# Hybrid layer step: recurrent mixing, S5 layer and two expert layers

A Trainium2 kernel in raw Bass, and a series of changes to it. Each change is traced through the code, then its result is given.

The kernel carries 520 rows (512 sequence positions and 8 samples) through a mixing layer, two expert layers and an S5 layer, with one instruction stream per engine ordered by named semaphores. Outside `experts`, PSUM is a ring of four two-bank slots. Inside `experts`, each round gives every expert up to `CAP` = 64 rows and runs 16 turns of two experts; a further round runs only if `n > r * CAP`. In a turn, rows are gathered into `XG`, transposed into `XT`, multiplied by `WGU`, gated through `SIL` and `ACTB`, transposed into `AT`, multiplied by `WD` into `ps[:, 6 + s, :]`, copied to `YE` and stored to `yd`. After the turns the gpsimd engine gathers `yd` into `YG`, and the vector engine adds it into `X`.

## The inputs

The reference program's inputs, by name, type and shape:

~~~text
x_prompt: float32 [1, 512, 1024]
x_sample: float32 [8, 1, 1024]
state_pool: float32 [1, 8, 15, 512]
state_mlstm_c: float32 [1, 8, 4, 128, 128]
state_mlstm_n: float32 [1, 8, 4, 128]
state_mlstm_m: float32 [1, 8, 4]
state_s5_re: float32 [1, 8, 64, 64]
state_s5_im: float32 [1, 8, 64, 64]
norm_mix: float32 [2, 1024]
norm_ffn: float32 [2, 1024]
norm_final: float32 [1024]
w_in_ab: float32 [1, 1024, 2568]
b_gates: float32 [1, 8]
pool_w: float32 [1, 4, 128, 128]
pool_scale: float32 [1, 512]
w_out_ab: float32 [1, 1024, 1024]
s5_lam_re: float32 [1, 64, 64]
s5_lam_im: float32 [1, 64, 64]
s5_log_step: float32 [1, 64]
s5_b_re: float32 [1, 64, 64, 16]
s5_b_im: float32 [1, 64, 64, 16]
s5_c_re: float32 [1, 64, 16, 64]
s5_c_im: float32 [1, 64, 16, 64]
s5_d: float32 [1, 1024]
w_glu: float32 [1, 1024, 2048]
moe_w_group: float32 [2, 1024, 4]
moe_b_group: float32 [2, 4]
moe_w_expert: float32 [2, 1024, 32]
moe_b_expert: float32 [2, 32]
moe_w_gate: float32 [2, 32, 1024, 256]
moe_w_up: float32 [2, 32, 1024, 256]
moe_w_down: float32 [2, 32, 256, 1024]
~~~

## The kernel

This version passes the check below. Parts that the changes do not touch are left out, as marked.

~~~python
from contextlib import ExitStack
from math import pi
import numpy as np
import concourse.bass as bass
from concourse import mybir
F32 = mybir.dt.float32
I32 = mybir.dt.int32
ALU = mybir.AluOpType
ACT = mybir.ActivationFunctionType
AX = mybir.AxisListType.X
P = 128
D = 1024
KC = D // P
SEQ = 512
NS = 8
NT = SEQ + NS
TILES = SEQ // P
ROWS = [P] * TILES + [NS]
HALF = NT // 2
H = 4
GU = 64
PAIRS = GU // 2
CW = 16
L = P // CW
NCH = SEQ // L
UC = NS + NCH + NS
SC = NCH + NS
E = 32
CAP = 64
ROUNDS = -(-NT // CAP)
EPS = 1e-6
NORM = {0: 0, 1: 1, 3: 2, 4: 3}
BIG = 1e30
KSCALE = float(P) ** -0.5
KROW = 2 * P - CW
KZERO = KROW - P
CONST = {}
# ... lines 38 to 43 left out
CONSTS = _at
def constants():
    c = np.zeros((P, CONSTS), np.float32)
    def put(name, a):
        at, n = CONST[name]
        c[:a.shape[0], at:at + n] = a.reshape(a.shape[0], n)
# ... lines 50 to 59 left out
    put("iota", np.tile(np.arange(CAP, dtype=np.float32), (P, 2)))
    put("eio", np.tile(np.arange(E, dtype=np.float32), (P, 1)))
    put("reve", np.tile(E - np.arange(E, dtype=np.float32), (P, 1)))
    put("revg", np.tile(4 - np.arange(4, dtype=np.float32), (P, 1)))
# ... lines 64 to 69 left out
    put("ramp", np.tile(np.stack([1.0 / np.minimum(2 ** (g + 1), t + 1) for g in range(4)])[None],
# ... lines 71 to 80 left out
X_AT = 0
CONST_AT = X_AT + 5 * D
GB_AT = CONST_AT + CONSTS + CONSTS % 2
WR_AT = GB_AT + D
SMALL_AT = WR_AT + 2 * (KC * 36 + 36)
STAGE_AT = SMALL_AT + 2198
ARENA = 207 * 256
class PsumRing:
    def __init__(self, jobs, full, freed):
        self.jobs, self.full, self.freed = jobs, full, freed
        self.at = {name: n for n, (name, _) in enumerate(jobs)}
        assert len(self.at) == len(jobs)
        seen, self.count = {}, []
        for _, eng in jobs:
            seen[eng] = seen.get(eng, 0) + 1
            self.count.append(seen[eng])
    def slot(self, *name):
        return self.at[name] % 4
    def wait_free(self, pe, *name):
        n = self.at[name]
        if n >= 4:
            self.wait_emptied(pe, *self.jobs[n - 4][0])
    def wait_full(self, eng, *name):
        eng.wait_ge(self.full, self.at[name] + 1)
    def wait_emptied(self, eng, *name):
        n = self.at[name]
        eng.wait_ge(self.freed[self.jobs[n][1]], self.count[n])
# ... lines 108 to 125 left out
    def router(l):
        return [((k, l, i), e) for i in range(5) for k, e in (("tr", "act"), ("lg", "dve"))] + [(("pos", l), "dve")]
# ... lines 128 to 137 left out
def bass_hybrid_step(nc, T):
    ctx = ExitStack()
    with ctx:
        sems = {}
        def sem(name):
            if name not in sems:
                sems[name] = ctx.enter_context(nc.semaphore(name))
            return sems[name]
        arena = ctx.enter_context(nc.sbuf_tensor("arena", [P, ARENA], F32))
        idx_list = ctx.enter_context(nc.sbuf_tensor("idx_list", [P, E], I32))
        idx_now = ctx.enter_context(nc.sbuf_tensor("idx_now", [P, 2], I32))
        idx_back = ctx.enter_context(nc.sbuf_tensor("idx_back", [P, 10], I32))
        most = ctx.enter_context(nc.sbuf_tensor("most", [P, 2], I32))
        ps = ctx.enter_context(nc.psum_tensor("ps", [P, 8, 512], F32))
        def place(at, *shape, parts=P, base=0):
            n = int(np.prod(shape))
            assert at + n <= ARENA
            a = arena[base:base + parts, at:at + n]
            if len(shape) == 2:
                a = a.rearrange("p (a b) -> p a b", a=shape[0])
            if len(shape) == 3:
                a = a.rearrange("p (a b c) -> p a b c", a=shape[0], b=shape[1])
            if len(shape) == 4:
                a = a.rearrange("p (a b c d) -> p a b c d", a=shape[0], b=shape[1], c=shape[2])
            return a
        def const(name, parts=P):
            at, n = CONST[name]
            return arena[0:parts, CONST_AT + at:CONST_AT + at + n]
        def spread(a, n):
            a = a.unsqueeze(len(a.shape))
            return a.broadcast_to(tuple(a.shape[:-1]) + (n,))
        def spread_mid(a, n):
            a = a.unsqueeze(1)
            return a.broadcast_to((a.shape[0], n) + tuple(a.shape[2:]))
        ident, before, ones, causal = const("ident"), const("before"), const("ones"), const("causal")
        X = place(X_AT, 5, D)
        GB = place(GB_AT, D)
        WR = [place(WR_AT + l * (KC * 36 + 36), KC, 36) for l in range(2)]
        BR = [place(WR_AT + l * (KC * 36 + 36) + KC * 36, 36) for l in range(2)]
        small_at = [SMALL_AT]
        def small(*shape, parts=P):
            at = small_at[0]
            small_at[0] += int(np.prod(shape))
            assert small_at[0] <= STAGE_AT
            return place(at, *shape, parts=parts)
        ss, var, root, rstd = small(5), small(5), small(5), small(5)
        LG = small(5, 36)
# ... lines 185 to 188 left out
        OH, PRE, POS = small(5, E), small(5, E), small(5, E)
# ... lines 190 to 192 left out
        RK, EID, QR = small(2, 5), small(2, 5), small(2, 5)
# ... lines 194 to 204 left out
        A = STAGE_AT
        def slot(*name):
            s = ring.slot(*name)
            return ps[:, 2 * s:2 * s + 2, :]
        def slot_flat(*name):
            return slot(*name).rearrange("p b n -> p (b n)")
        ring = PsumRing(jobs_of_kernel(), sem("psum_full"),
                        {"dve": sem("psum_emptied_by_dve"), "act": sem("psum_emptied_by_act")})
        def take(eng, *name):
            ring.wait_full(eng, *name)
        def give(eng, ins, *name):
            who = ring.jobs[ring.at[name]][1]
            ins.then_inc(ring.freed[who], 1)
            ring.wait_emptied(eng, *name)
        HH = place(A, 5, D)
        KB = place(A, NS * H, P)
        HT = place(A + 5120, KC, NT)
        WIN = [place(A + 9280 + 2048 * b, KC, 256) for b in range(2)]
        WG8 = place(A + 40000, KC, 8)
        WOUT = place(A + 5120, KC, D)
        Zk, Zq, Zv, Zo = (place(A + 13376 + 2080 * n, H, NT) for n in range(4))
        MIX = place(A + 13376, KC, NT)
        HM = place(A + 17536, 2, H, P)
        UE = place(A + 21696, H, 528)
        W = place(A + 23808, H, TILES, P)
        KT = place(A + 25856, TILES, H, P)
        DT = place(A + 25856, H, NT)
        V1 = place(A + 27936, TILES, H, 130)
        QT = place(A + 30016, H, SEQ)
        CN = place(A + 32064, TILES, H, 129)
        TU = [place(A + 34128 + 528 * b, 528) for b in range(2)]
        rows = [place(A + 35184 + NT * n, NT, parts=H) for n in range(8)]
        li, lf, bc_, ar, mr, wi, er, tr_ = rows
        CS = place(A + 35184, NS * H, P)
        PW = place(A + 39344, H, P)
        PB = place(A + 34128, SEQ, parts=120)
# ... lines 241 to 243 left out
        DB = place(A + 41524, NS * H)
        WGU = [place(A + 4096 * b, KC, 512) for b in range(2)]
        WD = [place(A + 8192 + 2048 * b, 2, D) for b in range(2)]
        XG = [place(A + 12288 + 512 * b, 512) for b in range(2)]
        XT = [place(A + 13312 + 512 * b, 4, P) for b in range(2)]
        SIL = [place(A + 14336 + P * b, P) for b in range(2)]
        ACTB = [place(A + 14592 + P * b, P) for b in range(2)]
        AT = [place(A + 14848 + P * b, P) for b in range(2)]
        YE = [place(A + 15104 + 512 * b, 512) for b in range(2)]
        OHR = place(A + 16128, 10, P)
        YG = place(A + 17408, 10, D)
        HB = place(A + 27648, 5, D)
        HTB = [place(A + 32768 + 1024 * b, KC, P) for b in range(2)]
        HC = place(A + 27648, 5, D)
        U = place(A, GU, UC)
        XK = place(A + 5120, L, D, parts=UC)
        RR, RI = place(A + 5120, PAIRS, NCH), place(A + 7168, PAIRS, NCH)
        HR, HI = place(A + 9216, PAIRS, SC), place(A + 11520, PAIRS, SC)
        CIN = [place(A + 5120 + 512 * n, PAIRS, CW) for n in range(4)]
        BD = [place(A + 7168 + 1024 * n, PAIRS, 2 * CW) for n in range(2)]
        KS = place(A + 9216, KC, P)
        T1, T2 = place(A + 10240, PAIRS, CW), place(A + 10752, PAIRS, CW)
        KZ = place(A + 11264, KC, KZERO)
        DSK = place(A + 12160, KC)
        VR, VI = place(A + 13824, PAIRS, L, CW), place(A + 17920, PAIRS, L, CW)
        TC, TS = place(A + 13824, PAIRS, NCH), place(A + 15872, PAIRS, NCH)
        R8, TMP = place(A + 17920, PAIRS, NCH), place(A + 19968, PAIRS, NCH)
        XR = [place(A + 19968 + 1024 * b, D, parts=UC) for b in range(2)]
        YK = place(A + 13824, L, D)
        M = place(A + 22016, PAIRS, 2, P)
        TT = place(A + 22016, GU, P)
        GR, GI = place(A + 30208, PAIRS, L + 1, CW), place(A + 34816, PAIRS, L + 1, CW)
        PWR, PWI = place(A + 39424, L + 1, PAIRS), place(A + 39424 + 288, L + 1, PAIRS)
        BBR, BBI = place(A + 40000, PAIRS, CW), place(A + 40512, PAIRS, CW)
        sp_ = [place(A + 41024 + 32 * n, PAIRS) for n in range(20)]
        H0R, H0I = place(A + 41632, PAIRS * NS), place(A + 41888, PAIRS * NS)
        SHR, SHI, SHT = (place(A + 40000 + 256 * n, PAIRS, NS) for n in range(3))
        HEND = place(A + 39424, 2, PAIRS)
        YT = place(A, KC, NT)
        WGL = [place(A + 22016 + 8192 * ch, KC, D) for ch in range(2)]
        SIG = [place(A + 5120 + 512 * b, 512) for b in range(2)]
        GT = [place(A + 6144 + 512 * b, 512) for b in range(2)]
        def y_views(q, b):
            return (YK[0:SC, :, q * P:(q + 1) * P].rearrange("p l (j b c) -> p b j l c", b=2, c=CW)[:, b],
                    slot("y", q)[0:SC, b, :].rearrange("p (j l c) -> p j l c", j=4, l=L))
# ... lines 289 to 293 left out
        def tile_rows(a, i):
            return a[0:ROWS[i], i, :]
        @block.sync
        def _(sp):
            def load(dst, src, name):
                sp.dma_start(dst, src).then_inc(sem(name), 16)
# ... lines 300 to 332 left out
            load(DB, sdd.rearrange("n h -> (n h)").partition_broadcast(P), "kb_in")
            sp.wait_ge(sem("kb_used"), 1)
            load(KB, sdq.rearrange("n (h k) -> (n h) k", h=H).partition_broadcast(P), "qb_in")
            sp.wait_ge(sem("cs_ready"), 1)
            sp.dma_start(T["c_s"], CS).then_inc(sem("stored"), 16)
            sp.wait_ge(sem("us_ready"), 1)
            sp.dma_start(T["pool_p"], UE[:, :, 528 - 15:528]).then_inc(sem("stored"), 16)
            sp.dma_start(T["pool_us"], us).then_inc(sem("stored"), 16)
            sp.wait_ge(sem("cn_ready"), 1)
            sp.dma_start(T["cn_p"], CN[:, TILES - 1]).then_inc(sem("stored"), 16)
            sp.dma_start(T["m_p"], mrun[:, TILES:TILES + 1]).then_inc(sem("stored"), 16)
            def experts(l):
                def turns(r):
                    with sp.Fori(0, E // 2) as k:
                        t = k + 16 * r
                        for s in range(2):
                            sp.wait_ge(sem(f"gu_done_{l}"), 2 * t)
                            e = 2 * k + s
                            sp.dma_start(WGU[s], T["w_gu"][l][bass.ds(e, 1)].rearrange("e p k n -> p (e k) n")
                                         ).then_inc(sem(f"wgu_in_{l}_{s}"), 16)
                        for s in range(2):
                            sp.wait_ge(sem(f"down_done_{l}"), 2 * t)
                            e = 2 * k + s
                            sp.dma_start(WD[s], T["w_down"][l][bass.ds(e, 1)].rearrange("e p k n -> p (e k) n")
                                         ).then_inc(sem(f"wd_in_{l}_{s}"), 16)
                turns(0)
                sp.wait_ge(sem("most_ready"), l + 1)
                n = sp.value_load(most[0:1, l:l + 1], min_val=0, max_val=NT)
                with sp.Fori(1, ROUNDS) as r:
                    with sp.If(n > r * CAP):
                        turns(r)
            sp.wait_ge(sem("x_mixed"), 1)
            load(GB, T["norms"][1], "norm_in")
            experts(0)
            sp.wait_ge(sem("x_moe"), 1)
            load(GB, T["norms"][2], "norm_in")
            for n in range(4):
                load(CIN[n], T["s5_cb"][n], "s5_in")
            load(sp_[0], T["s5_ls"], "s5_in")
            load(sp_[1], T["s5_lr"], "s5_in")
            load(sp_[2], T["s5_li"], "s5_in")
            load(DSK, T["s5_d"], "s5_in")
            load(H0R, T["s5_h0r"], "s5_in")
            load(H0I, T["s5_h0i"], "s5_in")
# ... lines 377 to 383 left out
            load(XK[NS:NS + NCH], hd[0:SEQ, :].rearrange("(k l) c -> k l c", l=L), "xk_in")
            load(XK[0:NS, L - 1, :], hd[SEQ:NT, :], "xk_in")
            load(XK[NS + NCH:UC, 0, :], hd[SEQ:NT, :], "xk_in")
            ring.wait_full(sp, "zs", 7)
            kg = kp.rearrange("(g c) n -> c g n", c=CW)
# ... lines 389 to 400 left out
            sp.wait_ge(sem("x_moe"), 2)
            load(GB, T["norms"][4], "norm_in")
            for i in range(5):
                sp.wait_ge(sem("h_4"), i + 1)
                sp.dma_start(T["y"][i * P:i * P + ROWS[i], :], tile_rows(HC, i)).then_inc(sem("stored"), 16)
            sp.wait_ge(sem("stored"), 16 * (1 + 2 + 1 + 2 + 2 + 3 + 5))
        @block.tensor
        def _(pe):
            def full(mm):
                mm.then_inc(ring.full, 1)
            def transposes(name, pieces):
                ring.wait_free(pe, *name)
                for out, in_ in pieces:
                    k = in_.shape[0]
                    mm = pe.transpose(out, in_, ident[0:k, 0:k])
                full(mm)
            pe.wait_ge(sem("consts"), 16)
            for i in range(5):
                n = ROWS[i]
                pe.wait_ge(sem("h_0"), i + 1)
                o = slot("ht", i)
                transposes(("ht", i), [(o[:, kc // 4, (kc % 4) * P:(kc % 4) * P + n], HH[0:n, i, kc * P:(kc + 1) * P])
                                       for kc in range(KC)])
            pe.wait_ge(sem("w_gates_in"), 16)
            for i in range(5):
                ring.wait_emptied(pe, "ht", i)
            ring.wait_free(pe, "gates")
            o = slot("gates")
            for b in range(2):
                for kc in range(KC):
                    for q in range(2):
                        mm = pe.matmul(o[32 * q:32 * q + H, b, 0:HALF], WG8[:, kc, H * q:H * q + H],
                                       HT[:, kc, b * HALF:(b + 1) * HALF], start=kc == 0, stop=kc == KC - 1)
            full(mm)
            def project(n):
                if n % 2 == 0:
                    pe.wait_ge(sem(f"w_in_{(n // 2) % 2}"), 16 * (n // 4 + 1))
                ring.wait_free(pe, "z", n)
                o = slot("z", n)
                w = WIN[(n // 2) % 2]
                for kc in range(KC):
                    for b in range(2):
                        mm = pe.matmul(o[:, b, 0:HALF], w[:, kc, (n % 2) * P:(n % 2 + 1) * P],
                                       HT[:, kc, b * HALF:(b + 1) * HALF], start=kc == 0, stop=kc == KC - 1)
                full(mm)
# ... lines 446 to 451 left out
            o = slot_flat("sg")
            transposes(("sg",), [(o[0:NS, 0:H], li[:, SEQ:NT]), (o[0:NS, H:2 * H], lf[:, SEQ:NT])])
            for h in range(H):
                ring.wait_free(pe, "bc", h)
# ... lines 456 to 460 left out
            o = slot("st")
            transposes(("st",), [(o[0:NS, q, h * P:(h + 1) * P], (Zk, Zq)[q][:, h, SEQ:NT])
                                 for q in range(2) for h in range(H)])
            for c in range(TILES):
# ... lines 465 to 550 left out
            def experts(l):
                def turns(r):
                    pe.wait_ge(sem(f"spots_{l}"), r + 1)
                    for q in range(10):
                        mm = pe.matmul(ps[:, 0, 0:E], OHR[:, q], oh[q // 5][:, q % 5], start=q == 0, stop=q == 9)
                    mm.then_inc(sem(f"list_done_{l}"), 1)
                    pe.wait_ge(sem(f"list_read_{l}"), r + 1)
                    pe.sem_inc(sem("round_marks"), 1)
                    with pe.Fori(0, E // 2) as k:
                        t = k + 16 * r
                        for s in range(2):
                            pe.wait_ge(sem(f"xg_in_{l}_{s}"), 16 * t + 16)
                            for b in range(4):
                                mm = pe.transpose(ps[:, s, b * P:(b + 1) * P], XG[s][:, b * P:(b + 1) * P], ident)
                            mm.then_inc(sem(f"xt_done_{l}"), 1)
                        for s in range(2):
                            pe.wait_ge(sem(f"wgu_in_{l}_{s}"), 16 * t + 16)
                            pe.wait_ge(sem(f"xt_ready_{l}"), 2 * t + s + 1)
                            for kc in range(KC):
                                for f in range(2):
                                    mm = pe.matmul(ps[CAP * f:CAP * f + CAP, 2 + s, 0:256],
                                                   XT[s][:, kc % 4, CAP * (kc // 4):CAP * (kc // 4) + CAP],
                                                   WGU[s][:, kc, 256 * f:256 * f + 256],
                                                   start=kc == 0, stop=kc == KC - 1)
                            mm.then_inc(sem(f"gu_done_{l}"), 1)
                        for s in range(2):
                            pe.wait_ge(sem(f"act_ready_{l}"), 2 * t + s + 1)
                            pe.transpose(ps[:, 4 + s, 0:P], ACTB[s], ident).then_inc(sem(f"at_done_{l}"), 1)
                        for s in range(2):
                            pe.wait_ge(sem(f"wd_in_{l}_{s}"), 16 * t + 16)
                            pe.wait_ge(sem(f"at_ready_{l}"), 2 * t + s + 1)
                            pe.wait_ge(sem(f"y_ready_{l}"), 2 * t)
                            for f in range(2):
                                for b in range(2):
                                    mm = pe.matmul(ps[CAP * b:CAP * b + CAP, 6 + s, :], AT[s][:, CAP * f:CAP * f + CAP],
                                                   WD[s][:, f, 512 * b:512 * b + 512], start=f == 0, stop=f == 1)
                            mm.then_inc(sem(f"down_done_{l}"), 1)
                    pe.wait_ge(sem(f"y_ready_{l}"), E * r + E)
                turns(0)
                n = pe.value_load(most[0:1, l:l + 1], min_val=0, max_val=NT)
                with pe.Fori(1, ROUNDS) as r:
                    with pe.If(n > r * CAP):
                        turns(r)
            router(0)
            experts(0)
            pe.wait_ge(sem("g_ready"), 1)
            ring.wait_free(pe, "k")
            o = slot_flat("k")
            for pb in range(8):
                for pq in range(4):
                    pr = 4 * pb + pq
                    out = o[32 * pq:32 * pq + 32, pb * P:(pb + 1) * P]
                    pe.matmul(out, BD[0][:, pr], GR[:, pr, 0:L], start=True, stop=False)
                    mm = pe.matmul(out, BD[1][:, pr], GI[:, pr, 0:L], start=False, stop=True)
            full(mm)
            pe.wait_ge(sem("v_ready"), 1)
# ... lines 607 to 662 left out
        def norm_squares(act, n, X_ready):
            junk = place(A + 5120, D) if n == 0 else place(A + 32768, D)
            for i in range(5):
                X_ready(i)
                ins = nc.scalar.activation(junk, X[:, i, :], ACT.Square, accum_out=ss[:, i:i + 1])
                ins.then_inc(sem("squares"), 1)
                act.wait_ge(sem("squares"), 5 * NORM[n] + i + 1)
            act.wait_ge(sem("var_ready"), NORM[n] + 1)
            nc.scalar.activation(root, var, ACT.Sqrt).then_inc(sem("root_ready"), 1)
        def norm_scale(dve, step, n, out):
            v = nc.vector
            dve.wait_ge(sem("squares"), 5 * NORM[n] + 5)
            v.tensor_scalar(var, ss, 1.0 / D, EPS, ALU.mult, ALU.add).then_inc(sem("var_ready"), 1)
            dve.wait_ge(sem("root_ready"), NORM[n] + 1)
            step(v.reciprocal(rstd, root))
            dve.wait_ge(sem("norm_in"), 16 * n + 16)
            for i in range(5):
                v.scalar_tensor_tensor(out[:, i, :], X[:, i, :], rstd[:, i:i + 1], GB, ALU.mult, ALU.mult
                                       ).then_inc(sem(f"h_{n}"), 1)
                dve.wait_ge(sem(f"h_{n}"), i + 1)
        def store_normed(act, n, src, done):
            for i in range(5):
                act.wait_ge(sem(f"h_{n}"), i + 1)
                act.dma_start(hd[i * P:i * P + ROWS[i], :], tile_rows(src, i)).then_inc(sem(done), 16)
        @block.scalar
        def _(act):
            a = nc.scalar
            chain = [0]
            def step(ins):
                chain[0] += 1
                ins.then_inc(sem("act_steps"), 1)
                act.wait_ge(sem("act_steps"), chain[0])
            def x_in(i):
                if i == TILES:
                    act.wait_ge(sem("x_cleared"), 1)
                act.wait_ge(sem(f"x_in_{i}"), 16)
            norm_squares(act, 0, x_in)
            for i in (1, 3):
                take(act, "ht", i)
                give(act, a.copy(HT[:, :, i * P:(i + 1) * P], slot("ht", i).rearrange("p b (k n) -> p (b k) n", n=P)),
                     "ht", i)
            act.wait_ge(sem("f_in"), 1)
            step(a.activation(er, lf, ACT.Abs))
            step(a.activation(er, er, ACT.Exp, scale=-1.0))
            a.activation(tr_, er, ACT.Ln, bias=1.0).then_inc(sem("softplus"), 1)
            def z_out(n, dst, func=ACT.Copy, scale=1.0):
                take(act, "z", n)
                give(act, a.activation(dst.rearrange("p (b n) -> p b n", b=2), slot("z", n)[:, :, 0:HALF], func,
                                       scale=scale), "z", n)
# ... lines 712 to 743 left out
                n = 2 * l + 1
                act.wait_ge(sem("x_mixed"), l + 1)
                norm_squares(act, n, lambda i: act.wait_ge(sem("x_tile"), 10 * l + i + 1))
                store_normed(act, n, HB, f"h_out_{l}")
                for i in range(5):
                    take(act, "tr", l, i)
                    m = ROWS[i]
                    give(act, a.copy(HTB[i % 2][:, :, 0:m],
                                     slot("tr", l, i).rearrange("p b (k n) -> p (b k) n", n=P)[:, :, 0:m]),
                         "tr", l, i)
                act.wait_ge(sem("dg_ready"), l + 1)
                a.activation(gexp, gexp, ACT.Exp).then_inc(sem("gexp_ready"), 1)
                act.wait_ge(sem("d12_ready"), l + 1)
                a.activation(dexp, dexp, ACT.Exp).then_inc(sem("dexp_ready"), 1)
            def experts(l):
                def turns(r):
                    for i in range(5):
                        act.wait_ge(sem(f"yg_in_{l}_{i}"), 32 * r)
                    act.sem_inc(sem("round_marks"), 1)
                    with act.Fori(0, E // 2) as k:
                        t = k + 16 * r
                        for s in range(2):
                            act.wait_ge(sem(f"xt_done_{l}"), 2 * t + s + 1)
                            a.copy(XT[s], ps[:, s, :].rearrange("p (b n) -> p b n", b=4)
                                   ).then_inc(sem(f"xt_ready_{l}"), 1)
                        for s in range(2):
                            act.wait_ge(sem(f"gu_done_{l}"), 2 * t + s + 1)
                            act.wait_ge(sem(f"act_ready_{l}"), 2 * t)
                            a.activation(SIL[s], ps[:, 2 + s, 0:P], ACT.Silu).then_inc(sem(f"silu_{l}"), 1)
                        for s in range(2):
                            act.wait_ge(sem(f"y_ready_{l}"), 2 * t + s + 1)
                            e = 2 * k + s
                            act.dma_start(yd[bass.ds(e, 1)].rearrange("e t (h c) -> h (e t) c", h=2), YE[s]
                                          ).then_inc(sem(f"y_out_{l}_{s}"), 16)
                    for s in range(2):
                        act.wait_ge(sem(f"y_out_{l}_{s}"), 256 * r + 256)
                    act.sem_inc(sem(f"y_all_out_{l}"), 1)
                turns(0)
                n = act.value_load(most[0:1, l:l + 1], min_val=0, max_val=NT)
                with act.Fori(1, ROUNDS) as r:
                    with act.If(n > r * CAP):
                        turns(r)
            router(0)
            experts(0)
            for i in range(5):
                act.wait_ge(sem("x_tile"), 5 + i + 1)
                act.dma_start(hd[i * P:i * P + ROWS[i], :], tile_rows(X, i)).then_inc(sem("x1_out"), 16)
            act.wait_ge(sem("s5_in"), 160)
            step(a.activation(sp_[0], sp_[0], ACT.Exp))
            act.sem_inc(sem("s5_dt"), 1)
            act.wait_ge(sem("s5_ath"), 1)
            step(a.activation(sp_[3], sp_[3], ACT.Exp))
# ... lines 796 to 816 left out
            def y_out(q):
                take(act, "y", q)
                step(a.copy(*y_views(q, 0)))
                give(act, a.copy(*y_views(q, 1)), "y", q)
            for q in range(1, 8, 2):
                y_out(q)
            for kc in range(KC):
# ... lines 824 to 827 left out
                step(a.activation(YT[:, kc, 0:SEQ].rearrange("p (k b l) -> p b l k", b=2, l=4),
                                  src[:, :, 0:4 * SC].rearrange("p b (l k) -> p b l k", l=4)[:, :, :, 0:NCH],
                                  ACT.Gelu_apprx_tanh))
                give(act, a.activation(YT[:, kc, SEQ:NT], src[:, 0, NCH:SC], ACT.Gelu_apprx_tanh), "yT", kc)
            for i in range(5):
                for ch in range(2):
# ... lines 834 to 840 left out
            experts(1)
            norm_squares(act, 4, lambda i: act.wait_ge(sem("x_tile"), 15 + i + 1))
        @block.vector
        def _(dve):
            v = nc.vector
            chain = [0]
            def step(ins):
                chain[0] += 1
                ins.then_inc(sem("dve_steps"), 1)
                dve.wait_ge(sem("dve_steps"), chain[0])
            def tt(out, a, b, op):
                step(v.tensor_tensor(out, a, b, op))
            def ts(out, a, s1, s2, op0, op1=ALU.bypass):
                step(v.tensor_scalar(out, a, s1, s2, op0, op1))
            def stt(out, a, s, b, op0, op1):
                step(v.scalar_tensor_tensor(out, a, s, b, op0, op1))
            v.memset(X[:, TILES, :], 0.0).then_inc(sem("x_cleared"), 1)
            norm_scale(dve, step, 0, HH)
            for i in (0, 2, 4):
                take(dve, "ht", i)
                n = ROWS[i]
                give(dve, v.tensor_copy(HT[:, :, i * P:i * P + n],
                                        slot("ht", i).rearrange("p b (k n) -> p (b k) n", n=P)[:, :, 0:n]), "ht", i)
            take(dve, "gates")
            dve.wait_ge(sem("small_in"), 16 * 7)
            g = slot("gates")
            ts(li.rearrange("p (b n) -> p b n", b=2), g[0:H, :, 0:HALF], bg[:, 0:1], None, ALU.add)
            give(dve, v.tensor_copy(lf.rearrange("p (b n) -> p b n", b=2), g[32:32 + H, :, 0:HALF]), "gates")
            ts(lf, lf, bg[:, 1:2], None, ALU.add)
            dve.sem_inc(sem("f_in"), 1)
            dve.wait_ge(sem("softplus"), 1)
            stt(lf, lf, 0.0, tr_, ALU.min, ALU.subtract)
            dve.wait_ge(sem("consts"), 16)
# ... lines 874 to 922 left out
            ring.wait_emptied(dve, "z", 11)
            step(v.tensor_copy(vs, Zv[:, :, SEQ:NT]))
            step(v.memset(V1[:, :, :, P:P + 1], 1.0))
            for c in range(TILES):
# ... lines 927 to 959 left out
            for g_ in range(4):
                w = 2.0 ** -(g_ + 1)
                tt(sos[:, g_], slot_flat("ws")[:, g_ * NS:(g_ + 1) * NS], us[:, g_], ALU.add)
                ins = v.scalar_tensor_tensor(DT[:, g_, SEQ:NT], sos[:, g_], w, us[:, g_], ALU.mult, ALU.subtract)
                if g_ < 3:
                    step(ins)
# ... lines 966 to 996 left out
            step(v.tensor_reduce(rs, KB, AX, ALU.add))
            tt(MIX[:, H:2 * H, SEQ:NT], rs.rearrange("p (n h) -> p h n", h=H), Zo[:, :, SEQ:NT], ALU.mult)
            dve.sem_inc(sem("mix_samples"), 1)
            for i in range(5):
# ... lines 1001 to 1006 left out
            def router(l):
# ... lines 1008 to 1015 left out
                def first_of(values, top, rev, out):
                    n = values.shape[-1]
                    step(v.tensor_reduce(top, values, AX, ALU.max))
                    tt(out, values, spread(top, n), ALU.is_equal)
                    tt(out, out, spread_mid(rev, 5), ALU.mult)
                    step(v.tensor_reduce(etop, out, AX, ALU.max))
                    tt(out, out, spread(etop, n), ALU.is_equal)
# ... lines 1023 to 1052 left out
                step(v.tensor_reduce(cntmax, o[:, 1, 0:E], AX, ALU.max))
                give(dve, v.tensor_copy(most[:, l:l + 1], cntmax), "pos", l)
                dve.sem_inc(sem("most_ready"), 1)
                for j in range(2):
# ... lines 1057 to 1065 left out
            def experts(l):
                def turns(r):
                    n = 19
                    def lstep(ins, k):
                        ins.then_inc(sem(f"list_steps_{l}"), 1)
                        dve.wait_ge(sem(f"list_steps_{l}"), n * r + k)
                    for q in range(10):
                        v.tensor_scalar(OHR[:, q], const("iota"), RK.rearrange("p j t -> p (j t)")[:, q:q + 1], None,
                                        ALU.is_equal).then_inc(sem(f"list_steps_{l}"), 1)
                    dve.wait_ge(sem(f"list_steps_{l}"), n * r + 10)
                    dve.sem_inc(sem(f"spots_{l}"), 1)
                    lstep(v.tensor_scalar(QR, RK, 0.0, None, ALU.is_ge), 11)
                    lstep(v.scalar_tensor_tensor(QR, RK, float(CAP), QR, ALU.is_lt, ALU.mult), 12)
                    lstep(v.tensor_scalar(QR, QR, -1e5, 1e5, ALU.mult, ALU.add), 13)
                    lstep(v.tensor_tensor(QR, QR, EID, ALU.add), 14)
                    lstep(v.tensor_tensor(idx_back[:, :], QR.rearrange("p j t -> p (j t)"),
                                          RK.rearrange("p j t -> p (j t)"), ALU.add), 15)
                    lstep(v.tensor_scalar(RK, RK, -float(CAP), None, ALU.add), 16)
                    dve.wait_ge(sem(f"list_done_{l}"), r + 1)
                    lstep(v.tensor_scalar(both, ps[:, 0, 0:E], 0.0, 4096.0, ALU.is_equal, ALU.mult), 17)
                    lstep(v.scalar_tensor_tensor(both, ps[:, 0, 0:E], 2.0, both, ALU.mult, ALU.add), 18)
                    lstep(v.tensor_scalar(idx_list[:, :], both, const("half"), None, ALU.add), 19)
                    dve.sem_inc(sem(f"list_read_{l}"), 1)
                    with dve.Fori(0, E // 2) as k:
                        t = k + 16 * r
                        for s in range(2):
                            dve.wait_ge(sem(f"silu_{l}"), 2 * t + s + 1)
                            v.tensor_tensor(ACTB[s], SIL[s], ps[:, 2 + s, P:2 * P], ALU.mult
                                            ).then_inc(sem(f"act_ready_{l}"), 1)
                        for s in range(2):
                            dve.wait_ge(sem(f"at_done_{l}"), 2 * t + s + 1)
                            v.tensor_copy(AT[s], ps[:, 4 + s, 0:P]).then_inc(sem(f"at_ready_{l}"), 1)
                        for s in range(2):
                            dve.wait_ge(sem(f"down_done_{l}"), 2 * t + s + 1)
                            dve.wait_ge(sem(f"y_out_{l}_{s}"), 16 * t)
                            v.tensor_copy(YE[s], ps[:, 6 + s, :]).then_inc(sem(f"y_ready_{l}"), 1)
                    for q in range(10):
                        i, j, m = q // 2, q % 2, ROWS[q // 2]
                        dve.wait_ge(sem(f"yg_in_{l}_{i}"), 32 * r + 32)
                        v.scalar_tensor_tensor(X[0:m, i, :], YG[0:m, q], pw_[j][0:m, i:i + 1], X[0:m, i, :],
                                               ALU.mult, ALU.add).then_inc(sem(f"combined_{l}"), 1)
                        dve.wait_ge(sem(f"combined_{l}"), 10 * r + q + 1)
                    dve.sem_inc(sem("round_marks"), 1)
                turns(0)
                n = dve.value_load(most[0:1, l:l + 1], min_val=0, max_val=NT)
                with dve.Fori(1, ROUNDS) as r:
                    with dve.If(n > r * CAP):
                        turns(r)
                for i in range(5):
                    dve.sem_inc(sem("x_tile"), 1)
                dve.sem_inc(sem("x_moe"), 1)
# ... lines 1117 to 1120 left out
            def cmul(outr, outi, ar_, ai_, br_, bi_, x1, x2, sign=1):
                tt(x1, ai_, bi_, ALU.mult)
                tt(outr, ar_, br_, ALU.mult)
                tt(outr, outr, x1, ALU.subtract if sign > 0 else ALU.add)
                tt(x2, ar_, bi_, ALU.mult)
                tt(outi, ai_, br_, ALU.mult)
                tt(outi, outi, x2, ALU.add if sign > 0 else ALU.subtract)
# ... lines 1128 to 1206 left out
            def u_out(q):
                take(dve, "u", q)
                give(dve, v.tensor_copy(U[:, 8 * q:8 * q + 8].rearrange("p (b j) n -> p b (j n)", b=2),
                                        slot("u", q)[:, :, 0:4 * UC]), "u", q)
# ... lines 1211 to 1286 left out
        def _(pool):
            g_ = nc.gpsimd
            chain = [0]
            def step(ins):
                chain[0] += 1
                ins.then_inc(sem("pool_steps"), 1)
                pool.wait_ge(sem("pool_steps"), chain[0])
            pool.wait_ge(sem("u_in"), 1)
            ring.wait_full(pool, "ws")
            ring.wait_emptied(pool, "kv", TILES - 1)
            for g in range(4):
                src = UE[:, g]
# ... lines 1299 to 1303 left out
                other = TU[(g + 1) % 2]
                step(g_.tensor_scalar(other[:, CW:528], src[:, CW:528], 2.0 ** -(g + 1), None, ALU.mult))
                ramp = const("ramp")[:, CW * g:CW * g + CW]
                step(g_.tensor_tensor(other[:, CW:2 * CW], src[:, CW:2 * CW], ramp, ALU.mult))
                step(g_.tensor_tensor(DT[:, g, 0:SEQ], other[:, CW:528], UE[:, g, CW:528], ALU.subtract))
                if g == 0:
                    pool.wait_ge(sem("ws_done"), 1)
                pool.sem_inc(sem("pool_mixed"), 1)
            def experts(l):
                pool.wait_ge(sem(f"h_out_{l}"), 80)
                pool.wait_ge(sem("xg_cleared"), l + 1)
                def turns(r):
                    pool.wait_ge(sem(f"list_read_{l}"), r + 1)
                    pool.sem_inc(sem("round_marks"), 1)
                    with pool.Fori(0, E // 2) as k:
                        t = k + 16 * r
                        pool.wait_ge(sem(f"xt_done_{l}"), 2 * t)
                        g_.tensor_copy(idx_now[:, :], idx_list[:, bass.ds(2 * k, 2)]).then_inc(sem(f"idx_{l}"), 1)
                        pool.wait_ge(sem(f"idx_{l}"), t + 1)
                        pool.sem_inc(sem("turn_marks"), 1)
                        for s in range(2):
                            g_.indirect_dma_start(out=XG[s], out_offset=None, in_=hd_halves,
                                                  in_offset=bass.IndirectOffsetOnAxis(ap=idx_now[:, s:s + 1], axis=0),
                                                  bounds_check=2 * NT - 1, oob_is_err=False
                                                  ).then_inc(sem(f"xg_in_{l}_{s}"), 16)
                    g_.memset(YG, 0.0).then_inc(sem(f"yg_cleared_{l}"), 1)
                    pool.wait_ge(sem(f"yg_cleared_{l}"), r + 1)
                    pool.wait_ge(sem(f"y_all_out_{l}"), r + 1)
                    pool.sem_inc(sem("round_marks"), 1)
                    for q in range(10):
                        i, j, m = q // 2, q % 2, ROWS[q // 2]
                        g_.indirect_dma_start(out=YG[0:m, q], out_offset=None, in_=yd_rows,
                                              in_offset=bass.IndirectOffsetOnAxis(
                                                  ap=idx_back[0:m, 5 * j + i:5 * j + i + 1], axis=0),
                                              bounds_check=E * CAP - 1, oob_is_err=False
                                              ).then_inc(sem(f"yg_in_{l}_{i}"), 16)
                turns(0)
                n = pool.value_load(most[0:1, l:l + 1], min_val=0, max_val=NT)
                with pool.Fori(1, ROUNDS) as r:
                    with pool.If(n > r * CAP):
                        turns(r)
            experts(0)
            experts(1)
_SHAPES = dict(hd=(NT, D), yd=(E, CAP, D), sdk=(NS, 512), sdq=(NS, 512), sdd=(NS, H), kp=(D, KROW))
_OUT = dict(y=(NT, D), pool_s=(NS, 14, 512), pool_p=(P, H, 15), pool_us=(P, H, NS), n_s=(NS, 512), m_s=(NS, H),
            c_s=(P, NS * H, P), cn_p=(P, H, 129), m_p=(H, 1), s5_p=(P, 2, PAIRS), s5_sr=(P, PAIRS, NS),
            s5_si=(P, PAIRS, NS))
def kernel(**inputs):
# ... lines 1352 to 1354 left out
    def kmajor(w):
        return w.reshape(KC, P, -1).transpose(1, 0, 2)
    def rep(a):
        return np.broadcast_to(a, (P,) + a.shape)
    def groups(a):
        a = a.reshape((PAIRS, P) + a.shape[2:])
        return a.swapaxes(0, 1)
# ... lines 1362 to 1392 left out
    for k, a in arrays.items():
        feed[f"in_{k}"] = a = np.ascontiguousarray(a)
        T[k] = nc.dram_tensor(f"in_{k}", a.shape, mybir.dt.from_np(a.dtype), kind="ExternalInput").ap()
    for k, s in _OUT.items():
        T[k] = nc.dram_tensor(f"out_{k}", s, F32, kind="ExternalOutput").ap()
    for k, s in _SHAPES.items():
        T[k] = nc.dram_tensor(f"scratch_{k}", s, F32, kind="Internal").ap()
# ... lines 1400 to 1402 left out
    def ungroup(a):
        a = a.swapaxes(0, 1)
        return a.reshape((GU, 64) + a.shape[2:])
# ... lines 1406 to 1414 left out
~~~

## The check

Each version is built for the chip and then run in the instruction-level simulator with its race detector on. The run must end, and the outputs must be finite and agree with the reference within bounds. A version can fail by a data race (a PSUM bank conflict among them), a semaphore race, a deadlock, NaN or inf, wrong values, a read of memory that it has not written, or a refusal by the build. The simulator fills memory that was never written with NaN and refuses most reads of bytes that still belong to an earlier tile.

## Change 1, to the kernel above

~~~diff
--- before.py
+++ after.py
@@ -346,12 +346,12 @@
                     with sp.Fori(0, E // 2) as k:
                         t = k + 16 * r
                         for s in range(2):
-                            sp.wait_ge(sem(f"gu_done_{l}"), 2 * t)
+                            sp.wait_ge(sem(f"gu_done_{l}"), 2 * t + 2)
                             e = 2 * k + s
                             sp.dma_start(WGU[s], T["w_gu"][l][bass.ds(e, 1)].rearrange("e p k n -> p (e k) n")
                                          ).then_inc(sem(f"wgu_in_{l}_{s}"), 16)
                         for s in range(2):
-                            sp.wait_ge(sem(f"down_done_{l}"), 2 * t)
+                            sp.wait_ge(sem(f"down_done_{l}"), 2 * t + 2)
                             e = 2 * k + s
                             sp.dma_start(WD[s], T["w_down"][l][bass.ds(e, 1)].rearrange("e p k n -> p (e k) n")
                                          ).then_inc(sem(f"wd_in_{l}_{s}"), 16)
@@ -414,6 +414,9 @@
                     k = in_.shape[0]
                     mm = pe.transpose(out, in_, ident[0:k, 0:k])
                 full(mm)
+            for l in range(2):
+                for name in ("gu_done", "down_done", "xt_done"):
+                    pe.sem_inc(sem(f"{name}_{l}"), 2)
             pe.wait_ge(sem("consts"), 16)
             for i in range(5):
                 n = ROWS[i]
@@ -574,7 +577,7 @@
                                                    start=kc == 0, stop=kc == KC - 1)
                             mm.then_inc(sem(f"gu_done_{l}"), 1)
                         for s in range(2):
-                            pe.wait_ge(sem(f"act_ready_{l}"), 2 * t + s + 1)
+                            pe.wait_ge(sem(f"act_ready_{l}"), 2 * t + s + 3)
                             pe.transpose(ps[:, 4 + s, 0:P], ACTB[s], ident).then_inc(sem(f"at_done_{l}"), 1)
                         for s in range(2):
                             pe.wait_ge(sem(f"wd_in_{l}_{s}"), 16 * t + 16)
@@ -692,6 +695,9 @@
                 chain[0] += 1
                 ins.then_inc(sem("act_steps"), 1)
                 act.wait_ge(sem("act_steps"), chain[0])
+            for l in range(2):
+                for s in range(2):
+                    act.sem_inc(sem(f"y_out_{l}_{s}"), 16)
             def x_in(i):
                 if i == TILES:
                     act.wait_ge(sem("x_cleared"), 1)
@@ -757,26 +763,27 @@
                 a.activation(dexp, dexp, ACT.Exp).then_inc(sem("dexp_ready"), 1)
             def experts(l):
                 def turns(r):
-                    for i in range(5):
-                        act.wait_ge(sem(f"yg_in_{l}_{i}"), 32 * r)
+                    if not isinstance(r, int):
+                        for i in range(5):
+                            act.wait_ge(sem(f"yg_in_{l}_{i}"), 32 * r)
                     act.sem_inc(sem("round_marks"), 1)
                     with act.Fori(0, E // 2) as k:
                         t = k + 16 * r
                         for s in range(2):
-                            act.wait_ge(sem(f"xt_done_{l}"), 2 * t + s + 1)
+                            act.wait_ge(sem(f"xt_done_{l}"), 2 * t + s + 3)
                             a.copy(XT[s], ps[:, s, :].rearrange("p (b n) -> p b n", b=4)
                                    ).then_inc(sem(f"xt_ready_{l}"), 1)
                         for s in range(2):
-                            act.wait_ge(sem(f"gu_done_{l}"), 2 * t + s + 1)
-                            act.wait_ge(sem(f"act_ready_{l}"), 2 * t)
+                            act.wait_ge(sem(f"gu_done_{l}"), 2 * t + s + 3)
+                            act.wait_ge(sem(f"act_ready_{l}"), 2 * t + 2)
                             a.activation(SIL[s], ps[:, 2 + s, 0:P], ACT.Silu).then_inc(sem(f"silu_{l}"), 1)
                         for s in range(2):
-                            act.wait_ge(sem(f"y_ready_{l}"), 2 * t + s + 1)
+                            act.wait_ge(sem(f"y_ready_{l}"), 2 * t + s + 3)
                             e = 2 * k + s
                             act.dma_start(yd[bass.ds(e, 1)].rearrange("e t (h c) -> h (e t) c", h=2), YE[s]
                                           ).then_inc(sem(f"y_out_{l}_{s}"), 16)
                     for s in range(2):
-                        act.wait_ge(sem(f"y_out_{l}_{s}"), 256 * r + 256)
+                        act.wait_ge(sem(f"y_out_{l}_{s}"), 256 * r + 272)
                     act.sem_inc(sem(f"y_all_out_{l}"), 1)
                 turns(0)
                 n = act.value_load(most[0:1, l:l + 1], min_val=0, max_val=NT)
@@ -854,6 +861,9 @@
                 step(v.tensor_scalar(out, a, s1, s2, op0, op1))
             def stt(out, a, s, b, op0, op1):
                 step(v.scalar_tensor_tensor(out, a, s, b, op0, op1))
+            for l in range(2):
+                for name in ("act_ready", "y_ready"):
+                    dve.sem_inc(sem(f"{name}_{l}"), 2)
             v.memset(X[:, TILES, :], 0.0).then_inc(sem("x_cleared"), 1)
             norm_scale(dve, step, 0, HH)
             for i in (0, 2, 4):
@@ -1096,8 +1106,8 @@
                             dve.wait_ge(sem(f"at_done_{l}"), 2 * t + s + 1)
                             v.tensor_copy(AT[s], ps[:, 4 + s, 0:P]).then_inc(sem(f"at_ready_{l}"), 1)
                         for s in range(2):
-                            dve.wait_ge(sem(f"down_done_{l}"), 2 * t + s + 1)
-                            dve.wait_ge(sem(f"y_out_{l}_{s}"), 16 * t)
+                            dve.wait_ge(sem(f"down_done_{l}"), 2 * t + s + 3)
+                            dve.wait_ge(sem(f"y_out_{l}_{s}"), 16 * t + 16)
                             v.tensor_copy(YE[s], ps[:, 6 + s, :]).then_inc(sem(f"y_ready_{l}"), 1)
                     for q in range(10):
                         i, j, m = q // 2, q % 2, ROWS[q // 2]
@@ -1317,7 +1327,7 @@
                     pool.sem_inc(sem("round_marks"), 1)
                     with pool.Fori(0, E // 2) as k:
                         t = k + 16 * r
-                        pool.wait_ge(sem(f"xt_done_{l}"), 2 * t)
+                        pool.wait_ge(sem(f"xt_done_{l}"), 2 * t + 2)
                         g_.tensor_copy(idx_now[:, :], idx_list[:, bass.ds(2 * k, 2)]).then_inc(sem(f"idx_{l}"), 1)
                         pool.wait_ge(sem(f"idx_{l}"), t + 1)
                         pool.sem_inc(sem("turn_marks"), 1)
~~~

The change starts `gu_done`, `down_done`, `xt_done`, `act_ready`, `y_ready` and `y_out` above zero, raises most waits on them to match, and skips the `yg_in` waits in round 0. Two things are to be checked: whether the tensor engine's unraised waits on `y_ready`, with what precedes them, keep `ps[:, 6 + s, :]` until it is copied, and whether every raised wait is matched by its semaphore's starting value.

The down matmuls write `ps[:, 6 + s, :]`, and the copy into `YE[s]` reads it and adds one to `y_ready`. From a start of 2, the wait for `2 * t` vouches only for copies through turn `t - 2`. Earlier in turn `t`, however, the tensor engine waits for `xt_ready` at `2 * t + s + 1`. The scalar engine makes those increments after its stores of turn `t - 1`, where its wait with `s` = 1 comes to `2 * t + 2` on `y_ready`: the start plus both copies of every turn through `t - 1`. So the banks are copied first. The wait for `E * r + E` leaves two copies open, but the next round's down matmuls stand behind the same `xt_ready` wait, and its list matmul uses bank 0. After `experts(0)` the next matmuls stand behind `g_ready`: the S5 inputs they are built from are loaded behind `x_moe`, which the vector engine raises after its copies.

The five raised counters start at 2, and their raised waits grew by 2. Each `y_out` starts at 16: `16 * t + 16` is the start plus `t` stores, and `256 * r + 272` is 16 plus 16 stores of 16 in each of `r + 1` rounds. The skipped `yg_in` waits asked for 0.

Verdict: it passes the check.

Result: the version passed the check.

## Change 2, on top of change 1

~~~diff
--- before.py
+++ after.py
@@ -695,9 +695,6 @@
                 chain[0] += 1
                 ins.then_inc(sem("act_steps"), 1)
                 act.wait_ge(sem("act_steps"), chain[0])
-            for l in range(2):
-                for s in range(2):
-                    act.sem_inc(sem(f"y_out_{l}_{s}"), 16)
             def x_in(i):
                 if i == TILES:
                     act.wait_ge(sem("x_cleared"), 1)
~~~

The change removes the scalar engine's opening `sem_inc` of 16 on each `y_out` semaphore and leaves every wait on them as it was. Two things are to be checked: whether the vector engine's wait for `16 * t + 16` on `y_out` can be met in the first turn, and whether the scalar engine's wait for `256 * r + 272` matches the increments its stores of `YE` make.

In the version it starts from, the vector engine waits for `16 * t + 16` on `y_out` before `v.tensor_copy(YE[s], ps[:, 6 + s, :])`. With the opening increment gone, `y_out_0_0` stands at 0 in turn 0 and the wait asks for 16. Those 16 come from the scalar engine's store of `YE[0]`. That store stands behind `act.wait_ge(sem(f"y_ready_{l}"), 2 * t + s + 3)`, which is 3; `y_ready_0` holds its start of 2, and the increment that takes it to 3 is carried by the very copy into `YE[0]` that the vector engine is holding back. The vector engine waits for the scalar engine and the scalar engine for the vector engine. The tensor engine finishes turn 0 and stops in turn 1 at `xt_ready` 3, with 2 counted, because the scalar engine cannot leave turn 0.

The round-end wait is a second mismatch. Sixteen turns of one 16-count store give 256 in round 0, against 272 asked. It lies after the loop on the scalar engine, so turn 0 deadlocks before it is reached.

Verdict: it deadlocks.

Result: the version deadlocked.

~~~text
DeadlockException: Deadlock detected!
simulate(): machine quiescent with 41 timeline(s) still parked — deadlock:
  core 0 I-1272: parked on DeviceAcquire { device: Engine { engine: PE, component: WAIT_STAGE }, role: OTHER, parts: DeviceParts { mask: 65535, mode: 0 } }
  core 0 I-1272: parked on SemWait { wait: SyncWait { sync_type: semaphore, id: 169, ant_name: Some("xt_ready_0"), wait_mode: sem_ge_reg, wait_value: None, wait_reg: Some("PE_tmp_1269") }, receive_overhead_ns: 29 }
  core 0 I-1273: parked on DeviceAcquire { device: Engine { engine: PE, component: WAIT_STAGE }, role: OTHER, parts: DeviceParts { mask: 65535, mode: 0 } }
  core 0 I-1274: parked on DeviceAcquire { device: Engine { engine: PE, component: WAIT_STAGE }, role: OTHER, parts: DeviceParts { mask: 65535, mode: 0 } }
[cut]
~~~

## Change 3, on top of change 1

~~~diff
--- before.py
+++ after.py
@@ -582,13 +582,13 @@
                         for s in range(2):
                             pe.wait_ge(sem(f"wd_in_{l}_{s}"), 16 * t + 16)
                             pe.wait_ge(sem(f"at_ready_{l}"), 2 * t + s + 1)
-                            pe.wait_ge(sem(f"y_ready_{l}"), 2 * t)
+                            pe.wait_ge(sem(f"y_ready_{l}"), 2 * t + 2)
                             for f in range(2):
                                 for b in range(2):
                                     mm = pe.matmul(ps[CAP * b:CAP * b + CAP, 6 + s, :], AT[s][:, CAP * f:CAP * f + CAP],
                                                    WD[s][:, f, 512 * b:512 * b + 512], start=f == 0, stop=f == 1)
                             mm.then_inc(sem(f"down_done_{l}"), 1)
-                    pe.wait_ge(sem(f"y_ready_{l}"), E * r + E)
+                    pe.wait_ge(sem(f"y_ready_{l}"), E * r + E + 2)
                 turns(0)
                 n = pe.value_load(most[0:1, l:l + 1], min_val=0, max_val=NT)
                 with pe.Fori(1, ROUNDS) as r:
~~~

The change raises by two the tensor engine's two waits on `y_ready`, one before the down-projection matmuls and one at the end of each round. Two things are to be checked: whether the wait for `2 * t + 2` can be met in every turn, the first included, and whether `y_ready` reaches exactly `E * r + E + 2` once the round's last `YE` copy is done.

In the version it starts from, `y_ready` begins at 2 and gains one with each copy into `YE[s]`, two per turn. In turn 0 the tensor engine asks for 2, which the start alone supplies. In turn `t` it asks for `2 * t + 2`: the start plus both copies of all `t` earlier turns, earlier rounds included since `t = k + 16 * r`. The copies of turn `t - 1` wait for `down_done` at `2 * (t - 1) + s + 3`, already raised by that turn's own matmuls, and for `y_out` from stores of turns before it. None of this needs the tensor engine's turn `t`, so no circle forms.

At the end of round `r` the copies number 32 for each of `r + 1` rounds, so `y_ready` stands at `2 + 32 * (r + 1)`, which is `E * r + E + 2`. The last copy, in turn `16 * r + 15` with `s` = 1, needs `down_done` at `32 * r + 34`. The tensor engine has given exactly that, 2 plus 32 per round, before it waits. The final wait is met exactly when that copy is done.

Verdict: it passes the check.

Result: the version passed the check.
